# A change to a kernel

A Trainium2 kernel in raw Bass. Each change is traced through the code before it is run; then its result is given, and at the end why.

## The inputs

From the reference program:

~~~python
D_MODEL = 1024
BATCH = 1
SEQ = 256
DEPTH = 2
HEAD_DIM = 64
BLOCK_Q = 128
ROPE_THETA = 10000.0
LN_EPS = 1e-5
N_SB_HEADS = D_MODEL // (2 * HEAD_DIM)
N_DSA_HEADS = D_MODEL // (2 * HEAD_DIM)
N_IDX_HEADS = 4
IDX_DIM = 64
DSA_TOPK_MAX = 256
N_DIFF_HEADS = D_MODEL // (2 * HEAD_DIM)
DIFF_DIM = HEAD_DIM
D_FF = ((-(-8 * D_MODEL // 3)) + 255) // 256 * 256
SB_W = N_SB_HEADS * HEAD_DIM
DSA_W = N_DSA_HEADS * HEAD_DIM
EVEN_SPLITS = (SB_W, SB_W, SB_W, DSA_W, HEAD_DIM, HEAD_DIM, N_IDX_HEADS * IDX_DIM, IDX_DIM, N_IDX_HEADS)
EVEN_IN = sum(EVEN_SPLITS)
EVEN_OUT = SB_W + DSA_W
DIFF_W = N_DIFF_HEADS * 2 * DIFF_DIM
N_EVEN = (DEPTH + 1) // 2
N_ODD = DEPTH // 2
ALPHA = (2 * DEPTH) ** 0.25
BETA = (8 * DEPTH) ** -0.25
F32 = jnp.float32
DEPTH_2 = 1
N_META = 16
HGRN_HEADS = 8
HGRN_EXPAND = 128
HGRN_FDIM = HGRN_HEADS * HGRN_EXPAND
HGRN_VDIM = D_MODEL
HGRN_HEAD_V = HGRN_VDIM // HGRN_HEADS
CONV_DIM = D_MODEL
CONV_WIDTH = 3
D_FF_2 = 2816
FFN_CONV_WIDTH = 3
def setup_inputs(seed=0):
    out = dict(first_inputs(seed))
    for name, value in second_inputs(seed + 1).items():
        if name != "x":
            out[name + "_2"] = value
    return out
def setup_inputs(seed=0):
    import zlib
    import numpy as np
    out = dict(_drawn_inputs(seed))
    spreads = {}
    factors = {'lam_q1': 187.456,
     'lam_k1': 36.576,
     'lam_q2': 8.0,
     'lam_k2': 8.0,
     'subln_g': 8.0,
     'lb_param_2': 8.0,
     'attn_norm_w_2': 2.86,
     'hgrn_norm_w_2': 31.603,
     'ffn_norm_w_2': 13.736,
     'ffn_conv_b_2': 20.764,
     'final_norm_w_2': 21.499}
    for name, (base, spread) in spreads.items():
        noise = np.random.default_rng([zlib.crc32(name.encode()), seed]).standard_normal(out[name].shape)
        drawn = base * np.exp(spread * noise) if base else spread * noise
        out[name] = jnp.asarray(drawn.astype(out[name].dtype))
    for name, factor in factors.items():
        out[name] = (out[name] * factor).astype(out[name].dtype)
    return out
~~~

## The kernel

This version passes the check below. Parts that the changes do not touch are left out, as marked.

~~~python
import math
from contextlib import ExitStack
import numpy as np
import concourse.bass as bass
from concourse import mybir
F32 = mybir.dt.float32
F32R = mybir.dt.float32r
I32 = mybir.dt.int32
ALU = mybir.AluOpType
ACT = mybir.ActivationFunctionType
P = 128
D = 1024
KT = D // P
T1 = 256
META = 16
T2 = META + T1
# ... lines 17 to 20 left out
UNIT = 1024
RAW = 8
SPLIT = 4
LEAD = 3
EARLY = 4
# ... lines 26 to 34 left out
LEVELS = (64, 32, 16, 8, 4, 2, 1)
ROUND = 1.5 * 2.0 ** 23
SEGMENTS = [
# ... lines 38 to 56 left out
def starts():
    out, stream, split, acc = {}, 0, 0, 0
# ... lines 59 to 64 left out
START, SPLIT_UNITS = starts()
MOD_UNITS = SEGMENTS[0][1]
SECTIONS = 6 * DEPTH
# ... lines 68 to 79 left out
for _name, _n in [
    ("inv", 1), ("sign", 1), ("ones", P), ("ident", P), ("rot", P), ("dup", P), ("rotdup", P), ("mean", P), ("mean_v", P),
    ("tri", P), ("neg8", P), ("past", 384), ("past_neg", 384), ("causal", 256), ("level", 7 * P), ("fresh", T2),
]:
    CST[_name] = _at
# ... lines 85 to 92 stand in the diff
        c[:, CST[name]:CST[name] + value.shape[1]] = value
    i = np.arange(P)
    put("ident", np.eye(P))
    put("mean", np.full((P, P), 1.0 / D))
    put("mean_v", np.full((P, P), 1.0 / P))
# ... lines 98 to 129 left out
SPARSE_AT = (14, 14, 15, 16, 16, 17, 18, 18)
TURN_AT = (17, 17, 18, 19, 19, 20, 21, 22)
# ... lines 132 to 138 stand in the diff
def build(nc, weights, side_weights, xT, metaT, vecs, consts, positions, c_row, out):
    with ExitStack() as ctx:
        def sb(name, shape, dt=F32, on=ctx):
            return on.enter_context(nc.sbuf_tensor(name, shape, dt))
        def sem(name):
            return ctx.enter_context(nc.semaphore(name))
        raw = sb("raw", [P, RAW, UNIT])
        whi = sb("whi", [P, SPLIT, UNIT], F32R)
        wlo = sb("wlo", [P, SPLIT, UNIT], F32R)
# ... lines 148 to 152 left out
        small = sb("small", [P, 96])
# ... lines 154 to 176 left out
        big = sb("big", [P, 3, KT * T2])
        lev = sb("lev", [P, 3, KT * T2])
        beside_flat = beside[:, :, :].rearrange("p k t -> p (k t)")
# ... lines 180 to 186 stand in the diff
            return t.rearrange("p k t -> p (k t)")
        relus = [big[:, 0, 512:1024], flat(tile[:, :, :])[:, 0:1024]]
        scores = [big[:, 0, 256 * qt:256 * qt + P * (qt + 1)] for qt in range(2)]
        stick_w = [big[:, n, 1600:1984] for n in range(2)]
        stick_z = [lev[:, 0, 0:384], lev[:, 0, 384:768], flat(qkv[:, 17:19, :])[:, 0:384]]
# ... lines 192 to 222 left out
        acc = [ctx.enter_context(nc.psum_tensor(f"acc{n}", [P, 512], F32)) for n in range(4)]
        aux = [ctx.enter_context(nc.psum_tensor(f"aux{n}", [P, 512], F32)) for n in range(4)]
        deep_banks = aux + acc
        ring = [acc[0], acc[1], acc[3]]
        idx_bank = {(0, 0): acc[2], (0, 1): aux[2], (1, 0): aux[3], (1, 1): aux[0]}
        sparse_bank = [ring[(SPARSE_AT[h] + 1) % 3] if h in (1, 4, 7) else acc[2] for h in range(HEADS)]
        turn_bank = [ring[(TURN_AT[h] + 1) % 3] if h in (1, 4) else aux[3] for h in range(HEADS)]
        diff_bank = [aux[n] for n in (1, 2, 1, 2, 3, 1, 0, 2)]
# ... lines 231 to 237 stand in the diff
            idx_mm relu_done s_mm s_masked p_exp p_ready tp_mm pt_ready pv_mm o_copied o_sq
            lam_prod lam_sum lam_exp ms_mm ms_std on_f32 a_hi a_ready y_ready y_read
            sig_ready conv_out y_conv gate_act lb_diff lb_exp f_ready logf_ready dist_ready decay_ready
            k_ready level_ready pair_mm pair_read last_ready last_exp kd_ready kd_mm kd_read
            state_mm state_ready out_mm head_sq out_read mean_read head_mm head_std gate_made head_f32 head_scaled
# ... lines 243 to 249 stand in the diff
         idx_mm, relu_done, s_mm, s_masked, p_exp, p_ready, tp_mm, pt_ready, pv_mm, o_copied, o_sq,
         lam_prod, lam_sum, lam_exp, ms_mm, ms_std, on_f32, a_hi, a_ready, y_ready, y_read,
         sig_ready, conv_out, y_conv, gate_act, lb_diff, lb_exp, f_ready, logf_ready, dist_ready, decay_ready,
# ... lines 253 to 258 stand in the diff
            return vec[0:rows, VEC[name] + n:VEC[name] + n + m]
# ... lines 260 to 268 stand in the diff
        def lin(i, m, per=8):
            return m if i is None else i * per + m
        class Steps:
            def __init__(self, eng, s):
                self.eng, self.s, self.n, self.i, self.per = eng, s, 0, None, 0
# ... lines 274 to 276 left out
            def wait(self, back=0):
                self.eng.wait_ge(self.s, lin(self.i, self.n - back, self.per))
        def each(eng, n, fn, head=0, tail=0, steps=None, per=0):
# ... lines 280 to 283 left out
            if rounds:
                first = steps.n if steps else 0
# ... lines 286 to 290 left out
                if steps:
                    assert steps.n - first == per, (steps.n - first, per)
                    steps.i, steps.n = None, first + per * rounds
            for j in range(head + 8 * rounds, n):
                fn(None, j)
# ... lines 296 to 303 stand in the diff
            eng.wait_ge(acc_free[a % 4], lin(i, a // 4 + 1, 2))
        def level_tiles(n):
            return lev[:, n % 3, :].rearrange("p (k t) -> p k t", k=KT)
# ... lines 307 to 316 left out
        PAIR_AT = {name: n + 1 for n, name in enumerate(ORDER)}
# ... lines 318 to 321 left out
        SEG = {name: n for name, n, _ in SEGMENTS}
# ... lines 323 to 325 left out
        block = ctx.enter_context(nc.Block())
# ... lines 327 to 333 stand in the diff
                sp.dma_start(raw[:, 2 * s:2 * s + 2, :].rearrange("p a b -> p (a b)"), weights[chunk])\
                    .then_inc(load_done[s], 16)
            def load_constants(part, signal):
# ... lines 337 to 362 stand in the diff
                def follow(i, j):
                    sp.wait_ge(lo_ready, lin(i, split0 + 2 * j + 2))
                    load((first // 2 + j) % slots, lin(i, first // 2 + j + slots, slots))
                rounds = chunks // slots if name != "even" else 0
# ... lines 367 to 374 left out
            for n in range(0, KT, 2):
                sp.wait_ge(out_ready, n + 2)
                sp.dma_start(out[:, n:n + 2, :], x[:, n:n + 2, META:T2]).then_inc(out_stored, 16)
            sp.wait_ge(out_stored, 16 * KT // 2)
        @block.scalar
        def _(act):
            st = Steps(act, act_step)
            A = nc.scalar.activation
            def split(i, m):
# ... lines 384 to 390 stand in the diff
                    if first is not None:
                        first(j)
                    if i is not None or EARLY <= m0 + j + LEAD < SPLIT_UNITS:
                        split(i, m0 + j + LEAD)
                    fn(i, j)
                each(act, SEG[seg], unit, max(head, 4 if m0 == 0 else 0), LEAD if seg == "down2" else tail, steps, per)
            def copy_hi(H, t):
                for n in range(KT):
                    act.wait_ge(h_f32, 8 * H + n - 7)
                    A(hhi[:, n, 0:t], tile[:, n % 4, 0:t], ACT.Copy).then_inc(hhi_ready, 1)
            def norm(L, t, eps, deviations=True):
                view = x[:, :, T2 - t:T2]
                nc.scalar.preload_act_table_set("natural_log_exp_and_others")
                for pair in range(KT // 2):
                    if deviations:
                        act.wait_ge(d_ready, 4 * L + pair + 1)
                    elif L == 4:
                        act.wait_ge(x_norm, 2 * pair + 2)
# ... lines 409 to 411 left out
                    else:
                        act.wait_ge(y_read, 16 + 2 * pair + 2)
                    sq = big[:, 0, 2 * pair * t:2 * pair * t + 2 * t].rearrange("p (k t) -> p k t", k=2)
                    A(sq, view[:, 2 * pair:2 * pair + 2, :], ACT.Square).then_inc(sq_ready, 1)
# ... lines 416 to 419 left out
            def h_of_norm(L):
                H = L + 1
                act.wait_ge(affine_ready, H)
# ... lines 423 to 426 left out
            act.wait_ge(row_loaded, 16)
            A(silu_rows[0], silu_rows[0], ACT.Silu).then_inc(csilu_ready, 1)
            act.wait_ge(small_loaded, 32)
            A(small[:, 0:KT], V("c", 0, KT), ACT.Silu).then_inc(csilu_ready, 1)
            act.wait_ge(angles_ready, 1)
            A(trig[:, 0, :], tile[:, 2, 0:T1], ACT.Sin).then_inc(trig_ready, 1)
            A(trig[:, 1, :], tile[:, 3, 0:T1], ACT.Sin, scale=C("sign", 1)).then_inc(trig_ready, 1)
            act.wait_ge(lb_diff, 1)
            A(small[:, 56:72], small[:, 56:72], ACT.Exp).then_inc(lb_exp, 1)
            def first_h(n):
                act.wait_ge(first_used, len([u for u in ON_VECTOR if u < 2 * n + 2]))
                if [u for u in ON_TENSOR if u // 2 == n]:
                    act.wait_ge(mods_ready, len([u for u in ON_TENSOR if u < 2 * n + 2]))
                if n >= 4:
                    act.wait_ge(h_ready, n - 3)
                st(A(tile[:, n % 4, 0:T1], x[:, n, META:T2], ACT.Identity, scale=M(0, 1, n), bias=M(0, 0, n)))
# ... lines 443 to 452 stand in the diff
            def token_copy(n, dst, bank):
                act.wait_ge(vt_mm, n + 1)
                A(dst, bank, ACT.Copy).then_inc(vt_read, 1)
# ... lines 456 to 462 left out
            def even_first(u):
# ... lines 464 to 477 left out
                for h in at_slot(TURN_AT, u):
# ... lines 479 to 481 left out
                    A(sparse_pt[h % 2], turn_bank[h][:, 0:384], ACT.Copy).then_inc(pt_ready, 1)
                for n, (at_, k, c) in enumerate(OUTS):
                    if at_ == u:
# ... lines 485 to 487 left out
                        A(mhi[:, k, 0:T1], aux[2][:, c:c + 256], ACT.Copy).then_inc(o_hi, 1)
            def even_then(u):
                if u in (8, 9):
                    part = slice(4 * (u - 8), 4 * (u - 8) + 4)
                    A(xa[:, part, :], x[:, part, META:T2], ACT.Copy, scale=ALPHA).then_inc(xa_ready, 1)
                for h in at_slot(SPARSE_AT, u):
                    for qt in range(2):
                        n = 2 * h + qt
                        act.wait_ge(s_masked, n + 1)
                        A(sparse_s(h, qt), sparse_s(h, qt), ACT.Exp, bias=small[:, 16 + n % 8:17 + n % 8], scale=-1.0,
                          accum_out=small[:, 24 + n % 8:25 + n % 8]).then_inc(p_exp, 1)
                if 0 <= u - STICK_AT < HEADS:
# ... lines 500 to 508 left out
                    A(e, e, ACT.Ln, bias=1.0).then_inc(soft_done, 1)
            def even_unit(i, j):
                unit_done(act, None, j)
                A(qkv[:, EVEN_TILES[j], 0:T1], (ring[j % 3] if j != 3 else aux[3])[:, 0:T1], ACT.Copy).then_inc(even_read, 1)
# ... lines 513 to 515 left out
            def ffn_tiles(seg, f, t):
                _, m0, a0 = START[seg]
                def high(i, k):
                    u = 2 * k + 1
                    acc_read(act, i, a0 + u)
                    A(ahi[:, lin(i, k, 4), 0:t], tile[:, k % 4, 0:t], ACT.Copy).then_inc(a_hi, 1)
                def unit(i, j):
                    k = j // 2
                    if f == 0 and i is None and j == 1:
                        A(silu_rows[1], silu_rows[0], ACT.Copy).then_inc(row_moved, 1)
# ... lines 526 to 541 left out
            _, m0d, a0d = START["odd"]
# ... lines 543 to 597 left out
            _, m0q, a0q = START["fqv"]
# ... lines 599 to 632 left out
            _, m0c, a0c = START["conv"]
# ... lines 634 to 641 left out
            def conv_unit(i, j):
                k, r = divmod(j, 3)
                bank = acc[(a0c + j) % 4]
                if r == 0:
# ... lines 646 to 650 left out
                    A(side[:, k % 2, 0:T4], bank[:, 0:T4], ACT.Copy).then_inc(acc_free[(a0c + j) % 4], 1)
# ... lines 652 to 659 left out
                if j == 17:
                    act.wait_ge(pair_mm, PAIR_AT[5, "meta"])
                    A(level_tiles(8)[:, :, META:T2], G[:, :, META:T2], ACT.Exp).then_inc(last_exp, 1)
                    A(small[:, 80:88], G[:, :, META + P - 1], ACT.Exp).then_inc(last_exp, 1)
                if j == 20:
                    kd_tokens()
                if j == 23:
                    for n in range(2):
                        act.wait_ge(state_mm, n + 1)
                        A(state(0)[:, 512 * n:512 * n + 512], aux[n][:, :], ACT.Copy).then_inc(state_ready, 1)
            segment("conv", conv_unit, head=24)
            _, m0b, a0b = START["gb"]
            def gb_unit(i, j):
# ... lines 673 to 680 left out
                A(side[:, j % 2, 0:T3], acc[(a0b + j) % 4][:, 0:T3], ACT.Sigmoid).then_inc(acc_free[(a0b + j) % 4], 1)
            segment("gb", gb_unit, head=8)
            _, m0g, a0g = START["gates"]
            def merged_high(k):
                act.wait_ge(head_f32, k + 1)
                A(mhi[:, k, 0:T3], tile[:, 2 + k % 2, 0:T3], ACT.Copy).then_inc(o_hi, 1)
            def gate_unit(i, j):
                k, r = divmod(j, 2)
                unit_done(act, None, m0g + j)
                if r == 0:
# ... lines 691 to 694 left out
                    A(side[:, k % 2, 0:T3], acc[(a0g + j) % 4][:, 0:T3], ACT.Sigmoid).then_inc(sig_ready, 1)
# ... lines 696 to 713 left out
            _, m0f, a0f = START["ffn2"]
            def silu(i, k):
                act.wait_ge(y_conv, lin(i, k + 1, 4))
# ... lines 717 to 719 left out
            def high(i, k):
                acc_read(act, i, a0f + 2 * k + 1)
                A(ahi[:, lin(i, k, 4), 0:T1], tile[:, k % 4, 0:T1], ACT.Copy).then_inc(a_hi, 1)
            def ffn2_unit(i, j):
                k = j // 2
                if j % 2 == 0:
                    unit_done(act, i, m0f + j)
                    if k >= 2:
                        act.wait_ge(y_conv, lin(i, k - 1, 4))
# ... lines 729 to 740 left out
        def _(dve):
            st = Steps(dve, dve_step)
# ... lines 743 to 749 stand in the diff
                def unit(i, j):
                    if first is not None:
                        first(j)
                    if i is not None or EARLY <= m0 + j + LEAD < SPLIT_UNITS:
                        if m0 + j + LEAD >= SPLIT:
                            dve.wait_ge(units_done, lin(i, m0 + j + LEAD - SPLIT + 1))
                        split(i, m0 + j + LEAD)
                    fn(i, j)
                each(dve, SEG[seg], unit, max(head, 4 if m0 == 0 else 0), LEAD if seg == "down2" else tail, steps, per)
# ... lines 759 to 769 stand in the diff
                dve.wait_ge(side_used, KT * (n - 2))
            def h_tiles(H, t, make, lag=2):
                for n in range(KT + lag):
                    if n < KT:
                        if n >= 4:
                            dve.wait_ge(h_ready, 8 * H + n - 3)
                        make(n)
                    if n >= lag:
                        k = n - lag
                        dve.wait_ge(hhi_ready, 8 * H + k + 1)
                        low(hlo[:, k, 0:t], tile[:, k % 4, 0:t], hhi[:, k, 0:t]).then_inc(h_ready, 1)
            MODULATION = {1: (0, 3), 2: (1, 0), 3: (1, 3)}
            def subtract_mean(L):
                dve.wait_ge(mean_ready, L + 1)
                for pair in range(KT // 2):
                    part = x[:, 2 * pair:2 * pair + 2, META:T2]
                    mean = aux[0][:, 0:T1].unsqueeze(1).to_broadcast([P, 2, T1])
                    v.tensor_tensor(part, part, mean, ALU.subtract).then_inc(d_ready, 1)
            def prepare_affine(L):
# ... lines 789 to 791 left out
                st(v.tensor_tensor(affine[:, L, 1, :], V("ln_b", 8 * L, 8), scale, ALU.mult))
                st.wait()
# ... lines 794 to 799 stand in the diff
                dve.wait_ge(std_ready, L + 1)
                H = L + 1
                for n in range(KT + 1):
                    if n < KT:
                        if n >= 4:
                            dve.wait_ge(h_ready, 8 * H + n - 3)
                        v.scalar_tensor_tensor(tile[:, n % 4, 0:T1], x[:, n, META:T2], affine[:, L, 0, n:n + 1], rstd[:, 0:T1],
                                               ALU.mult, ALU.mult).then_inc(h_f32, 1)
                    if n >= 1:
                        k = n - 1
                        dve.wait_ge(hhi_ready, 8 * H + k + 1)
                        v.scalar_tensor_tensor(hlo[:, k, 0:T1], tile[:, k % 4, 0:T1], affine[:, L, 1, k:k + 1],
                                               hhi[:, k, 0:T1].bitcast(F32), ALU.add, ALU.subtract).then_inc(h_ready, 1)
# ... lines 813 to 853 left out
            st(v.tensor_tensor(small[:, 72:80], V("lb", 0, KT), V("lb", KT, KT), ALU.max))
            st.wait()
            v.tensor_tensor(small[:, 56:64], V("lb", 0, KT), small[:, 72:80], ALU.subtract)
            v.tensor_tensor(small[:, 64:72], V("lb", KT, KT), small[:, 72:80], ALU.subtract).then_inc(lb_diff, 1)
            dve.wait_ge(csilu_ready, 1)
# ... lines 859 to 892 stand in the diff
            best = [small[:, 40:48], small[:, 80:88]]
            assert TOPK == sum(8 * n for n in TOP_AT.values())
            def even_rope(n, tiles, doubled):
# ... lines 896 to 911 left out
                v.tensor_tensor(t_, a, b, ALU.add).then_inc(rope_done, 1)
            def index_scores():
# ... lines 914 to 918 left out
                for n in range(4):
                    for qt in range(2):
# ... lines 921 to 923 left out
                        at_ = (2 * (n % 2) + n // 2) * w
# ... lines 925 to 963 left out
            def even_first(u):
# ... lines 965 to 973 left out
                for h in at_slot(SPARSE_AT, u):
# ... lines 975 to 977 left out
                    for qt in range(2):
                        n = 2 * h + qt
                        w = P * (qt + 1)
                        v.tensor_tensor_reduce(sparse_s(h, qt), sparse_bank[h][:, P * qt:P * qt + w], scores[qt], -0.125, 3e38,
                                               ALU.add, ALU.min, small[:, 16 + n % 8:17 + n % 8]).then_inc(s_masked, 1)
# ... lines 983 to 1027 left out
            def residual_wide(seg):
                _, m0, a0 = START[seg]
                def unit(i, j):
# ... lines 1031 to 1052 left out
            def ffn_tiles(seg, f, between):
                _, m0, a0 = START[seg]
# ... lines 1055 to 1058 left out
                def unit(i, j):
# ... lines 1060 to 1100 left out
            def rope_pair(h):
                dve.wait_ge([rot_loaded0, rot_loaded1][h % 2], 64 * (h // 2 + 1))
                dve.wait_ge(rope_done, 5 + h)
                pair = qkv[:, h:h + 9:8, 0:T1]
# ... lines 1105 to 1186 left out
            _, m0q, a0q = START["fqv"]
# ... lines 1188 to 1192 left out
            def distances(n):
# ... lines 1194 to 1197 left out
                first, second, end = (Ellipsis, slice(0, b)), (Ellipsis, slice(b, 2 * b)), (Ellipsis, slice(b - 1, b))
# ... lines 1199 to 1202 left out
            def level_scale(n):
                dve.wait_ge(decay_ready, n + 1)
                m, q_, k_ = (level_blocks(n, t) for t in (level_tiles(n), Q, K))
                first, second = (Ellipsis, slice(0, LEVELS[n])), (Ellipsis, slice(LEVELS[n], 2 * LEVELS[n]))
                v.tensor_tensor(m[second], m[second], q_[second], ALU.mult)
                v.tensor_tensor(m[first], m[first], k_[first], ALU.mult).then_inc(level_ready, 1)
            def read_same(e):
                at_ = PAIR_AT["same", e]
# ... lines 1211 to 1296 left out
            _, m0c, a0c = START["conv"]
# ... lines 1298 to 1346 left out
            _, m0b, a0b = START["gb"]
# ... lines 1348 to 1366 left out
            _, m0g, a0g = START["gates"]
# ... lines 1368 to 1405 left out
            _, m0f, a0f = START["ffn2"]
# ... lines 1407 to 1441 left out
        def _(pe):
            mm = nc.tensor.matmul
# ... lines 1444 to 1452 left out
            def wide(seg, span, ready=None, before=0, tiles=1, ahead=None, head=1, of=(hhi, hlo), tail=0, first=0):
                _, m0, a0 = START[seg]
# ... lines 1455 to 1457 left out
                def first_units():
                    for j in range(first):
                        pe.wait_ge(lo_ready, m0 + j + 1)
# ... lines 1461 to 1468 left out
                def unit(i, j):
# ... lines 1470 to 1476 left out
                    pe.wait_ge(lo_ready, lin(i, m + 1))
                    if a >= 4:
                        acc_read(pe, i, a - 4)
                    for k in range(KT):
                        if j == 0 and ready is not None:
                            pe.wait_ge(ready, before + k // tiles + 1)
# ... lines 1483 to 1486 left out
            def deep(seg, f, t):
                _, m0, a_end = START[seg]
                def unit(i, j):
                    m = m0 + j
                    pe.wait_ge(lo_ready, lin(i, m + 1))
                    pe.wait_ge(a_ready, lin(i, FT * f + j + 1))
# ... lines 1493 to 1502 left out
            def keep_warm(n, bank, values):
                for _ in range(n):
                    mm(bank[:, 0:values.shape[1]], C("ones"), values, start=True, stop=True)
            def stats(L, t, deviations=True):
# ... lines 1507 to 1517 left out
                for pair in range(KT // 2):
                    pe.wait_ge(sq_ready, 4 * L + pair + 1)
                    for n in range(2 * pair, 2 * pair + 2):
                        ins = mm(aux[1][:, 0:t], C("mean"), big[:, 0, n * t:n * t + t], start=n == 0, stop=n == KT - 1)
                ins.then_inc(var_ready, 1)
                if L < 6:
                    keep_warm(6 if L == 3 else 5, aux[2], C("past", 256))
            def mod_products(unit):
# ... lines 1526 to 1533 stand in the diff
                ins = three(bank[:, 0:T1], u, k, hhi[:, k, 0:T1], hlo[:, k, 0:T1], k == 0, k == KT - 1)
                if k == KT - 1:
                    ins.then_inc(units_done, 1)
            def rotate_even(bank, tiles, reads):
# ... lines 1538 to 1541 left out
            def double_even(tr):
                mm(aux[1][:, 0:256], C("dup"), qkv[:, tr, 0:T1], start=True, stop=True)
                mm(aux[1][:, 256:512], C("rotdup"), qkv[:, tr, 0:T1], start=True, stop=True).then_inc(rope_mm, 1)
# ... lines 1545 to 1557 left out
            def sparse_scores(h):
# ... lines 1559 to 1563 left out
                else:
                    pe.wait_ge(s_masked, 2 * max(g for g in range(h) if sparse_bank[g] is acc[2]) + 2)
# ... lines 1566 to 1571 left out
            def sparse_turn(h):
# ... lines 1573 to 1575 left out
                elif h >= 2:
                    pe.wait_ge(pt_ready, max(g for g in range(h) if turn_bank[g] is aux[3]) + 1)
# ... lines 1578 to 1580 left out
            def sparse_out(h):
# ... lines 1582 to 1587 left out
                mm(o[:, P:T1], values[1], t_[:, 2 * P:3 * P], start=False, stop=True).then_inc(pv_mm, 1)
            def logits(h):
# ... lines 1590 to 1597 left out
                mm(aux[0][:, T1:384], k_[:, P:T1], q_[:, P:T1], start=True, stop=True).then_inc(z_ready, 1)
# ... lines 1599 to 1616 left out
            def even_pieces(u):
# ... lines 1618 to 1657 left out
                elif done and u <= max(at_ for at_, _, _ in OUTS):
                    pe.wait_ge(o_done, done)
                for h in at_slot(WEIGH_AT, u):
# ... lines 1661 to 1683 stand in the diff
            even_pieces(EARLY - 1)
            for u in range(EARLY, SEG["even"]):
# ... lines 1686 to 1688 left out
                pe.wait_ge(lo_ready, u + 1)
# ... lines 1690 to 1698 left out
            def half(seg, pieces, made, outs):
                m0 = START[seg][1]
                for r, (o, k) in enumerate(outs):
                    pieces(r)
                    pe.wait_ge(lo_ready, m0 + r + 1)
# ... lines 1704 to 1754 left out
            def diff_out(h):
# ... lines 1756 to 1768 left out
                mm(o[:, P:T1], diff_tok(1, h), t_[:, 2 * P:3 * P], start=False, stop=True).then_inc(pv_mm, 1)
            def diff_mean(h):
                pe.wait_ge(o_sq, h + 1)
                mm(diff_bank[h][:, 256:512], C("mean_v"), diff_sq(h), start=True, stop=True).then_inc(ms_mm, 1)
# ... lines 1773 to 1934 left out
            wide("ffn2", lambda j: (T3 - T1, T3) if j % 2 else (0, T3), h_ready, 40, first=3)
            deep("down2", 2, T1)
# ... lines 1937 to 1953 stand in the diff
                    acc_read(pool, None, a)
# ... lines 1955 to 1960 left out
                    pool.dma_start(b[to:to + 32], source[of:of + 32]).then_inc([rot_loaded0, rot_loaded1][h % 2], 16)
# ... lines 1962 to 1968 stand in the diff
            nc.gpsimd.memset(qkv[:, 0:KT, 0:T2 - T3], 0.0).then_inc(pool_step, 1)
# ... lines 1970 to 1979 left out
def kernel(**inputs):
# ... lines 1981 to 1987 left out
        return w.reshape(KT, P, P).transpose(1, 0, 2).reshape(P, UNIT) if u in ON_TENSOR else w.T
# ... lines 1989 to 1994 left out
    parts = {
# ... lines 1996 to 2003 left out
    for n in range(DEPTH):
        parts[f"ffn{n}"] = interleave(host_wide(a["w_gate"][n]), host_wide(a["w_up"][n]))
        parts[f"down{n}"] = a["w_down"][n].reshape(FT, P, UNIT)
# ... lines 2007 to 2013 stand in the diff
    side_stream = np.stack([section(n, k).T for n in range(2, SECTIONS) for k in range(KT)])
    lam = np.zeros((P, 4), np.float32)
# ... lines 2016 to 2026 left out
    vec = np.concatenate([vecs[n] for n in sorted(vecs, key=VEC.get)], 1)
    assert vec.shape == (P, NVEC)
    def by_feature(t):
# ... lines 2030 to 2036 stand in the diff
    nc = bacc.Bacc("TRN2", target_bir_lowering=False, num_devices=1)
# ... lines 2038 to 2043 left out
~~~

## The check

Each version is built for the chip and then run in the instruction-level simulator with its race detector on. The run must end, and the outputs must be finite and agree with the reference within bounds. A version can fail by a data race, a semaphore race, a deadlock, NaN or inf, wrong values, a read of memory that it has not written, or a refusal by the build. The simulator fills memory that was never written with NaN and refuses most reads of bytes that still belong to an earlier tile.

## Change 1, to the kernel above

~~~diff
--- before.py
+++ after.py
@@ -85,8 +85,14 @@
     _at += _n
 NCST = _at
 CST_PARTS = (0, CST["ident"], CST["mean"], CST["level"], NCST)
-ON_TENSOR = (9, 13)
+ON_TENSOR = (5, 7, 9, 13)
 ON_VECTOR = [u for u in range(MOD_UNITS) if u not in ON_TENSOR]
+FIRST_CHUNKS = ["m0", "m1", "w0", "m2", "m3", "w1", "m4", "m5", "m6", "m7"]
+SIDE_SLOT = [n % 5 for n in range(24)] + [n % 4 for n in range(24, 80)]
+def side_turn(n):
+    return SIDE_SLOT[:n + 1].count(SIDE_SLOT[n])
+def side_last(n):
+    return max((m for m in range(n) if SIDE_SLOT[m] == SIDE_SLOT[n]), default=None)
 def constants():
     c = np.zeros((P, NCST), np.float32)
     def put(name, value):
@@ -132,7 +138,7 @@
 WEIGH_AT = (18, 18, 19, 20, 21, 21, 22, 23)
 STICK_AT = 15
 TOP_AT = {8: 1, 9: 1, 10: 2, 11: 1, 12: 2, 13: 1}
-SIDE_AT = [1, 2, 3, 15, 16, 17, 18] + [u for u in range(19, 27) for _ in range(2)] + [27]
+SIDE_AT = [5, 5, 15, 16, 17, 18] + [u for u in range(19, 27) for _ in range(2)]
 OUTS = [(18, 4, 256), (20, 5, 256), (20, 0, 0), (21, 6, 256), (22, 1, 0), (23, 7, 256), (24, 2, 0), (26, 3, 0)]
 TWO_PI = (6.28125, 0.0019340515136718750, 2 * math.pi - 6.28125 - 0.0019340515136718750)
 PI_BELOW = 3.1415925
@@ -180,7 +186,7 @@
         def at_slot(table, u):
             return [h for h, at_ in enumerate(table) if at_ == u]
         silu_rows = [big[:, 2, 0:D], lev[:, 0, 1088:1088 + D]]
-        mod_ring = [lev[:, 1, 0:2 * D], lev[:, 2, 0:2 * D]]
+        mod_ring = [lev[:, 1, 0:D], lev[:, 1, D:2 * D], lev[:, 2, 0:D], lev[:, 2, D:2 * D], big[:, 1, 0:D]]
         def even_tok(n):
             return big[:, n, 1088:1600]
         def flat(t):
@@ -231,7 +237,7 @@
         load_done = [sem(f"load_done{n}") for n in range(RAW // 2)]
         acc_free = [sem(f"acc_free{n}") for n in range(4)]
         names = """hi_ready lo_ready units_done small_loaded cst_loaded masks_loaded levels_loaded x_loaded meta_loaded row_loaded pos_loaded act_step dve_step pool_step
-            csilu_ready row_moved first_used first_mm side_loaded0 side_loaded1 side_used mods_ready affine_ready xa_ready
+            csilu_ready row_moved last_loaded first_used first_mm side_loaded0 side_loaded1 side_loaded2 side_loaded3 side_loaded4 side_used mods_ready affine_ready xa_ready
             x_norm h_f32 hhi_ready h_ready angles_ready trig_ready
             mean_ready d_ready sq_ready var_ready std_ready vt_mm vt_read rope_mm rope_done
             rot_loaded0 rot_loaded1 xs_ready xs_done z_ready z_masked soft_done even_read sp_ready tri_done xmin_done w_ready sb_mm o_hi o_done
@@ -243,7 +249,7 @@
             qg_ready half_ready half_read out_ready out_stored""".split()
         S = {n: sem(n) for n in names}
         (hi_ready, lo_ready, units_done, small_loaded, cst_loaded, masks_loaded, levels_loaded, x_loaded, meta_loaded, row_loaded, pos_loaded, act_step, dve_step, pool_step,
-         csilu_ready, row_moved, first_used, first_mm, side_loaded0, side_loaded1, side_used, mods_ready, affine_ready, xa_ready,
+         csilu_ready, row_moved, last_loaded, first_used, first_mm, side_loaded0, side_loaded1, side_loaded2, side_loaded3, side_loaded4, side_used, mods_ready, affine_ready, xa_ready,
          x_norm, h_f32, hhi_ready, h_ready, angles_ready, trig_ready,
          mean_ready, d_ready, sq_ready, var_ready, std_ready, vt_mm, vt_read, rope_mm, rope_done,
          rot_loaded0, rot_loaded1, xs_ready, xs_done, z_ready, z_masked, soft_done, even_read, sp_ready, tri_done, xmin_done, w_ready, sb_mm, o_hi, o_done,
@@ -253,6 +259,7 @@
          k_ready, level_ready, pair_mm, pair_read, last_ready, last_exp, kd_ready, kd_mm, kd_read,
          state_mm, state_ready, out_mm, head_sq, out_read, mean_read, head_mm, head_std, gate_made, head_f32, head_scaled,
          qg_ready, half_ready, half_read, out_ready, out_stored) = (S[n] for n in names)
+        side_loaded = [side_loaded0, side_loaded1, side_loaded2, side_loaded3, side_loaded4]
         def C(name, n=P, rows=P, at=0):
             return cst[0:rows, CST[name] + at:CST[name] + at + n]
         def V(name, n=0, m=1, rows=P):
@@ -260,9 +267,16 @@
         def mod_column(unit):
             a = KT * (1 - unit % 2) + unit // 2
             return mods[:, a:a + 1], V("b_mod", a)
+        def chunk_place(name):
+            at_ = FIRST_CHUNKS.index(name)
+            return at_ % (RAW // 2), 16 * (at_ // (RAW // 2) + 1)
         def mod_place(unit):
-            place = unit if unit < RAW else unit + EARLY
-            return place % RAW, 16 * (place // RAW + 1)
+            s, loaded = chunk_place(f"m{unit // 2}")
+            return 2 * s + unit % 2, loaded
+        def raw_unit(i, m):
+            if i is None and m < EARLY:
+                return raw[:, 2 * chunk_place(f"w{m // 2}")[0] + m % 2, :]
+            return raw[:, (m + MOD_UNITS) % RAW, :]
         def M(layer, section, k, m=1):
             a = (layer * 6 + section) * KT + k
             return mods[:, a:a + m]
@@ -296,8 +310,11 @@
         def mine(i, j):
             return j if i is None else i * 8 + j
         def unit_loaded(eng, i, m):
-            c = 2 if i is None and m < EARLY else (m + MOD_UNITS) // RAW + 1
-            eng.wait_ge(load_done[((m + MOD_UNITS) % RAW) // 2], lin(i, 16 * c, 16))
+            if i is None and m < EARLY:
+                s, loaded = chunk_place(f"w{m // 2}")
+                eng.wait_ge(load_done[s], loaded)
+            else:
+                eng.wait_ge(load_done[((m + MOD_UNITS) % RAW) // 2], lin(i, 16 * ((m + MOD_UNITS) // RAW + 1), 16))
         def unit_done(eng, i, m):
             eng.wait_ge(units_done, lin(i, m + 1))
         def acc_read(eng, i, a):
@@ -327,7 +344,6 @@
         @block.sync
         def _(sp):
             sp.dma_start(vec[:, :], vecs).then_inc(small_loaded, 16)
-            sp.dma_start(silu_rows[0], c_row.partition_broadcast(P)).then_inc(row_loaded, 16)
             sp.dma_start(pos[:, :], positions.partition_broadcast(P)).then_inc(pos_loaded, 16)
             slots = RAW // 2
             def load(s, chunk):
@@ -337,26 +353,42 @@
                 a, b = CST_PARTS[part:part + 2]
                 sp.dma_start(cst[:, a:b], consts[:, a:b]).then_inc(signal, 16)
             load_constants(0, small_loaded)
-            for s in range(slots):
-                load(s, s)
-            sp.dma_start(x[:, :, META:T2], xT.rearrange("p (k t) -> p k t", k=KT)).then_inc(x_loaded, 16)
+            sp.dma_start(silu_rows[0], c_row.partition_broadcast(P)).then_inc(row_loaded, 16)
             def mods_taken(unit):
                 sp.wait_ge(first_used, len([u for u in ON_VECTOR if u < unit + 2]))
                 if [u for u in ON_TENSOR if u // 2 == unit // 2]:
                     sp.wait_ge(first_mm, len([u for u in ON_TENSOR if u < unit + 2]))
-            for c in range(RAW // 2):
-                mods_taken(2 * c)
-                load(c % slots, c + slots)
-            for c in range(EARLY // 2):
-                sp.wait_ge(lo_ready, 2 * c + 2)
-                load(c % slots, RAW // 2 + c + slots)
-            for c in range((MOD_UNITS - RAW) // 2):
-                mods_taken(RAW + 2 * c)
-                load((RAW + EARLY) // 2 % slots + c if c < 2 else c - 2, (RAW + EARLY) // 2 + c + slots)
-                if c == 0:
-                    load_constants(1, cst_loaded)
+            def load_halves(s, chunk):
+                sp.dma_start(raw[:, 2 * s, :], weights[chunk][:, 0:UNIT]).then_inc(load_done[s], 16)
+                sp.dma_start(raw[:, 2 * s + 1, :], weights[chunk][:, UNIT:2 * UNIT]).then_inc(last_loaded, 16)
+            load(0, 0)
+            load(1, 1)
+            sp.dma_start(x[:, :, META:T2], xT.rearrange("p (k t) -> p k t", k=KT)).then_inc(x_loaded, 16)
+            load(2, 2)
+            load(3, 3)
+            mods_taken(0)
+            load(0, 4)
+            mods_taken(2)
+            load(1, 5)
+            sp.wait_ge(lo_ready, 2)
+            load(2, 6)
+            mods_taken(4)
+            load(3, 7)
+            mods_taken(6)
+            load(0, 8)
+            sp.wait_ge(lo_ready, 4)
+            load_halves(1, 9)
+            load_constants(1, cst_loaded)
+            mods_taken(8)
+            load(2, 10)
+            mods_taken(10)
+            load(3, 11)
             sp.dma_start(x[:, :, 0:META], metaT.rearrange("p (k t) -> p k t", k=KT)).then_inc(meta_loaded, 16)
             load_constants(2, masks_loaded)
+            mods_taken(12)
+            load(0, 12)
+            mods_taken(14)
+            load(1, 13)
             for name, n, kind in SEGMENTS[1:]:
                 first, split0, _ = START[name]
                 chunks = min(n // 2, CHUNKS - slots - first // 2)
@@ -384,7 +416,7 @@
                 unit_loaded(act, i, m)
                 if m >= SPLIT:
                     act.wait_ge(units_done, lin(i, m - SPLIT + 1))
-                A(whi[:, m % SPLIT, :], raw[:, (m + MOD_UNITS) % RAW, :], ACT.Copy).then_inc(hi_ready, 1)
+                A(whi[:, m % SPLIT, :], raw_unit(i, m), ACT.Copy).then_inc(hi_ready, 1)
             def segment(seg, fn, head=0, steps=None, per=0, first=None, tail=0):
                 m0 = START[seg][1]
                 def unit(i, j):
@@ -443,10 +475,11 @@
                 st.wait()
                 A(hhi[:, n, 0:T1], tile[:, n % 4, 0:T1], ACT.Copy).then_inc(hhi_ready, 1)
             act.wait_ge(x_loaded, 16)
-            for n in range(EARLY):
-                first_h(n)
-            for m in range(EARLY):
-                split(None, m)
+            for pair in (0, 2):
+                first_h(pair)
+                first_h(pair + 1)
+                split(None, pair)
+                split(None, pair + 1)
             for n in range(EARLY, KT):
                 first_h(n)
             nc.scalar.preload_act_table_set("natural_log_exp_and_others")
@@ -743,7 +776,7 @@
             v = nc.vector
             def split(i, m):
                 dve.wait_ge(hi_ready, lin(i, m + 1))
-                v.tensor_tensor(wlo[:, m % SPLIT, :], raw[:, (m + MOD_UNITS) % RAW, :], whi[:, m % SPLIT, :].bitcast(F32),
+                v.tensor_tensor(wlo[:, m % SPLIT, :], raw_unit(i, m), whi[:, m % SPLIT, :].bitcast(F32),
                                 ALU.subtract).then_inc(lo_ready, 1)
             def segment(seg, fn, head=0, steps=None, per=0, first=None, tail=0):
                 m0 = START[seg][1]
@@ -759,11 +792,10 @@
             def low(dst, src, high):
                 return v.tensor_tensor(dst, src, high.bitcast(F32), ALU.subtract)
             def side_sum(n):
-                if n % 2 == 0:
-                    dve.wait_ge([side_loaded0, side_loaded1][n // 2 % 2], 16 * (n // 4 + 1))
+                dve.wait_ge(side_loaded[SIDE_SLOT[n]], 16 * side_turn(n))
                 if n == 24:
                     dve.wait_ge(row_moved, 1)
-                part = mod_ring[n // 2 % 2][:, D * (n % 2):D * (n % 2) + D]
+                part = mod_ring[SIDE_SLOT[n]]
                 v.tensor_tensor_reduce(part, part, silu_rows[n >= 24], 1.0, V("b_mod", 2 * KT + n), ALU.mult, ALU.add,
                                        mods[:, 2 * KT + n:2 * KT + n + 1]).then_inc(side_used, 1)
             def sections_made(n):
@@ -794,6 +826,9 @@
                 v.tensor_tensor(affine[:, L, 1, :], affine[:, L, 1, :], shift, ALU.add).then_inc(affine_ready, 1)
             def normalize(L, sections):
                 subtract_mean(L)
+                if L == 0:
+                    for n in range(len(SIDE_AT), 24):
+                        side_sum(n)
                 sections_made(sections)
                 prepare_affine(L)
                 dve.wait_ge(affine_ready, L + 1)
@@ -859,34 +894,45 @@
             def mod_sum(unit):
                 slot, loaded = mod_place(unit)
                 column, bias = mod_column(unit)
-                dve.wait_ge(load_done[slot // 2], loaded)
+                if unit == MOD_UNITS - 1:
+                    dve.wait_ge(last_loaded, 16)
+                else:
+                    dve.wait_ge(load_done[slot // 2], loaded)
                 v.tensor_tensor_reduce(raw[:, slot, :], raw[:, slot, :], silu_rows[0], 1.0, bias, ALU.mult, ALU.add, column)\
                     .then_inc(first_used, 1)
             def mod_taken(unit):
                 n = ON_TENSOR.index(unit)
                 column, bias = mod_column(unit)
                 dve.wait_ge(first_mm, n + 1)
-                v.tensor_tensor(column, aux[0][:, n:n + 1], bias, ALU.add).then_inc(mods_ready, 1)
+                v.tensor_tensor(column, aux[n % 3][:, 0:1], bias, ALU.add).then_inc(mods_ready, 1)
             def first_low(n):
                 dve.wait_ge(hhi_ready, n + 1)
                 low(hlo[:, n, 0:T1], tile[:, n % 4, 0:T1], hhi[:, n, 0:T1]).then_inc(h_ready, 1)
-            for unit in range(RAW):
+            for unit in range(4):
                 mod_sum(unit)
-            for n in range(EARLY):
-                first_low(n)
-            for m in range(EARLY):
-                split(None, m)
+            first_low(0)
+            first_low(1)
+            split(None, 0)
+            split(None, 1)
+            mod_sum(4)
+            mod_sum(6)
+            mod_taken(5)
+            first_low(2)
+            mod_taken(7)
+            first_low(3)
+            split(None, 2)
+            split(None, 3)
             mod_sum(8)
+            mod_taken(9)
             mod_sum(10)
-            mod_taken(9)
+            first_low(4)
             mod_sum(11)
-            first_low(4)
             mod_sum(12)
             first_low(5)
             mod_sum(14)
             mod_taken(13)
+            first_low(6)
             mod_sum(15)
-            first_low(6)
             first_low(7)
             nothing = lambda i, j: None
             masks = [C("causal", P * (qt + 1), at=P * (1 - qt)) for qt in range(2)]
@@ -1526,8 +1572,10 @@
                 slot, loaded = mod_place(unit)
                 n = ON_TENSOR.index(unit)
                 pe.wait_ge(load_done[slot // 2], loaded)
+                if n >= 3:
+                    pe.wait_ge(mods_ready, n - 2)
                 for k in range(KT):
-                    ins = mm(aux[0][:, n:n + 1], raw[:, slot, P * k:P * k + P], small[:, k:k + 1], start=k == 0, stop=k == KT - 1)
+                    ins = mm(aux[n % 3][:, 0:1], raw[:, slot, P * k:P * k + P], small[:, k:k + 1], start=k == 0, stop=k == KT - 1)
                 ins.then_inc(first_mm, 1)
             def first_products(u, k):
                 bank = (ring + [aux[3]])[u]
@@ -1661,23 +1709,30 @@
                     sparse_out(h)
                 if 0 <= u - STICK_AT - 4 < HEADS:
                     stick_sum(u - STICK_AT - 4)
+            def early_products(units, tiles):
+                for k in tiles:
+                    pe.wait_ge(h_ready, k + 1)
+                    for u in units:
+                        first_products(u, k)
             pe.wait_ge(small_loaded, 32)
-            for pair in range(0, EARLY, 2):
-                pe.wait_ge(lo_ready, pair + 2)
-                for k in range(EARLY):
-                    pe.wait_ge(h_ready, k + 1)
-                    first_products(pair, k)
-                    first_products(pair + 1, k)
+            pe.wait_ge(x_loaded, 16)
+            keep_warm(14, acc[2], C("ones"))
             pe.wait_ge(csilu_ready, 2)
+            pe.wait_ge(lo_ready, 2)
+            early_products((0, 1), (0, 1))
+            mod_products(5)
+            keep_warm(3, acc[2], C("ones"))
+            mod_products(7)
+            early_products((0, 1), (2, 3))
+            keep_warm(2, acc[2], C("ones"))
             mod_products(9)
-            for k in range(EARLY, KT):
-                pe.wait_ge(h_ready, k + 1)
-                for u in range(EARLY - 1):
-                    first_products(u, k)
-                if k == EARLY:
-                    mod_products(13)
-                elif k < KT - 1:
-                    keep_warm(3, acc[2], C("ones"))
+            pe.wait_ge(lo_ready, 4)
+            early_products((2, 3), range(EARLY))
+            early_products(range(EARLY - 1), (4,))
+            mod_products(13)
+            early_products(range(EARLY - 1), (5, 6))
+            keep_warm(2, acc[2], C("ones"))
+            early_products(range(EARLY - 1), (7,))
             for k in range(EARLY, KT):
                 first_products(EARLY - 1, k)
             pe.wait_ge(cst_loaded, 16)
@@ -1937,17 +1992,13 @@
             stats(6, T1, deviations=False)
         @block.gpsimd
         def _(pool):
-            side_loaded = [side_loaded0, side_loaded1]
-            def load_side(n):
-                pool.dma_start(mod_ring[n % 2], side_weights[n]).then_inc(side_loaded[n % 2], 16)
             def load_sides(a, b):
                 for n in range(a, b):
-                    pool.wait_ge(side_used, 2 * n - 2)
-                    load_side(n)
+                    if side_last(n) is not None:
+                        pool.wait_ge(side_used, side_last(n) + 1)
+                    pool.dma_start(mod_ring[SIDE_SLOT[n]], side_weights[n]).then_inc(side_loaded[SIDE_SLOT[n]], 16)
             pool.wait_ge(first_used, len(ON_VECTOR))
-            load_side(0)
-            load_side(1)
-            load_sides(2, 36)
+            load_sides(0, 72)
             a0d = START["odd"][2]
             def turn_pair(h):
                 for a in range(a0d + 2 * h, a0d + 2 * h + 2):
@@ -1962,7 +2013,7 @@
             for h in range(HEADS):
                 turn_pair(h)
             pool.wait_ge(o_done, 16)
-            load_sides(36, 40)
+            load_sides(72, 80)
             pool.wait_ge(x_norm, 8)
             nc.gpsimd.memset(xa[:, :, :], 0.0).then_inc(pool_step, 1)
             nc.gpsimd.memset(meta_pairs[:, :, :], 0.0).then_inc(pool_step, 1)
@@ -2007,7 +2058,8 @@
     for name, n, _ in SEGMENTS:
         assert parts[name].shape[0] == n, name
     mod, first = parts["mod"], parts["even"]
-    stream = np.concatenate([mod[:RAW], first[:EARLY], mod[RAW:], first[EARLY:]] + [parts[name] for name, _, _ in SEGMENTS[2:]])
+    begin = [{"m": mod, "w": first}[name[0]][2 * int(name[1:]):2 * int(name[1:]) + 2] for name in FIRST_CHUNKS]
+    stream = np.concatenate(begin + [first[EARLY:]] + [parts[name] for name, _, _ in SEGMENTS[2:]])
     def in_chunks(units):
         n = len(units) // 2
         return np.ascontiguousarray(units.reshape(n, 2, P, UNIT).transpose(0, 2, 1, 3)).reshape(n, P, 2 * UNIT)
@@ -2030,7 +2082,7 @@
         n = t.shape[0]
         return np.ascontiguousarray(t.T.reshape(KT, P, n).transpose(1, 0, 2)).reshape(P, KT * n)
     arrays = {
-        "weights": in_chunks(stream), "side_weights": in_chunks(side_stream), "xT": by_feature(a["x"][0]), "metaT": by_feature(a["meta_tokens_2"]),
+        "weights": in_chunks(stream), "side_weights": np.ascontiguousarray(side_stream), "xT": by_feature(a["x"][0]), "metaT": by_feature(a["meta_tokens_2"]),
         "vecs": np.ascontiguousarray(vec), "consts": constants(), "positions": a["positions"],
         "c_row": np.asarray(a["c"], np.float32),
     }
~~~

### Trace

1. Hunks in order.
- Constants: `ON_TENSOR` grows to (5, 7, 9, 13); new `FIRST_CHUNKS`, `SIDE_SLOT`, `side_turn`, `side_last`.
- `SIDE_AT`: 24 entries become 22.
- `mod_ring`: two 2048-wide buffers become five 1024-wide ones; the fifth is `big[:, 1, 0:D]`.
- Semaphores: `last_loaded`, `side_loaded2..4` added.
- `chunk_place`, `mod_place`, `raw_unit`, `unit_loaded`: new raw slots for the early chunks.
- SP: load order rewritten, the c_row load moved, `load_halves` added.
- ACT: h tiles and splits interleaved.
- DVE: `side_sum` per unit, two side sums inside `normalize(0)`, start-up reordered, `mod_taken` reads `aux[n % 3]`.
- PE: `mod_products` writes `aux[n % 3]`; start-up rewritten.
- Pool: one DMA per side unit.
- Host: stream order; `side_weights` shaped per unit.

2. Slots. With 4 slots, `chunk_place` gives m0 (0,16), m1 (1,16), w0 (2,16), m2 (3,16), m3 (0,32), w1 (1,32), m4 (2,32), m5 (3,32), m6 (0,48), m7 (1,48). SP issues `load(0,0)` through `load_halves(1, 9)` with those same slot and chunk pairs. Chunks 10 to 13 go to slots 2, 3, 0, 1. For m=4, `unit_loaded` asks slot (20%8)//2=2 for 16*(20//8+1)=48, the third load of slot 2. For m=8 it asks slot 0 for 64, the fourth. The host's `begin + [first[EARLY:]]` has 20 units, ten chunks, in that order. Fourteen chunks are loaded before the segment loop, as before (4+4+2+4), so the loop's indices stay in step.

3. Can a raw slot be overwritten while still read? ON_VECTOR is 0,1,2,3,4,6,8,10,11,12,14,15, and DVE runs its sums in exactly that order.
- m3 over m0: `first_used` 2. w1 over m1: 4.
- m4 over w0: `lo_ready` 2, by which time both splits have read it.
- m5 over m2: `first_used` 5 and `first_mm` 1 (unit 5).
- m6 over m3: 6 and 2. m7 over w1: `lo_ready` 4.
- chunk 10 over m4: 7 and 3. Chunk 11 over m5: 9.
- chunk 12 over m6: 10 and 4. Chunk 13 over m7: 12.

Every reader is counted, and each wait implies that the slot's former load had arrived.

4. Does splitting m7 over two semaphores leave a mixed count? The Trainium skill's DMA page warns that two DMAs in flight on one semaphore can satisfy a wait early. Here the first half raises `load_done[1]` to 48 and the second raises only `last_loaded`. Unit 14 waits for 48; unit 15 takes `dve.wait_ge(last_loaded, 16)`. The next increment of `load_done[1]` is behind `first_used` 12, which includes unit 15.

5. Deadlock at start-up, run in parallel.
- DVE sums 0..3 need m0, m1 and `csilu_ready`. ACT `first_h(0)`, `first_h(1)` need `first_used` 2 and 4. ACT then splits 0 and 1 from w0; DVE does lows 0, 1 and splits 0, 1, so `lo_ready` is 2 and `h_ready` is 2.
- PE runs units 0, 1 over k=0,1, then `mod_products(5)` (m2 has no predecessor), giving `first_mm` 1, and `mod_products(7)` (m3, already released), giving 2.
- DVE sums 4, 6, takes 5, and does `first_low(2)`. ACT `first_h(2)` needs `first_used` 5 and `mods_ready` 1, both available. `mod_taken(7)` then lets `first_h(3)` run at `mods_ready` 2.
- PE gets `h_ready` 3 and 4. `mod_products(9)` needs m4, behind `lo_ready` 2. DVE splits 2, 3 come from ACT's splits after `first_h(3)`; w1 needs only `first_used` 4.

No cycle so far.

6. The rest of start-up. DVE sums 8, takes 9, sums 10, then waits `hhi_ready` 5. ACT `first_h(4)` needs `first_used` 7, `mods_ready` 3 and `h_ready` 1: all earlier in DVE's order. PE reaches `h_ready` 5, then `mod_products(13)` with m6 (`load_done[0]` 48, behind `first_used` 6 and `first_mm` 2) and `mods_ready` 1. DVE sums 11, 12, low 5 (`first_used` 9), sum 14 (m7 behind `lo_ready` 4), `mod_taken(13)`. Low 6 needs `first_used` 10 and `mods_ready` 4; low 7 needs 12, reached by sum 15. It finishes.

7. PSUM banks. The skill's PSUM page says TensorE writing while VectorE accesses the same bank and quadrant raises an error. Products 5, 7, 9 use aux[0], aux[1], aux[2] and 13 returns to aux[0]. Does product 13 meet DVE's read of product 5? `if n >= 3: pe.wait_ge(mods_ready, n - 2)` waits for that read at n=3. Meanwhile PE writes acc[0], acc[1], acc[3] (`ring`), aux[3] (unit 3) and acc[2] (`keep_warm`), none of them read by DVE then. Each open accumulation has its own bank, so no start flag clears another's bits. Later aux use follows `h_ready` 8, which DVE signals after all four `mod_taken` reads.

8. Products' completeness. Units 0,1 get k=0,1, then 2,3, then 4, then 5,6, then 7. Unit 2 gets 0..3, 4, 5,6, 7. Unit 3 gets 0..3, then the closing loop's 4..7. `units_done` comes in order 0,1,2,3. Units 2 and 3 start after `lo_ready` 4. `keep_warm(14, acc[2], C("ones"))` reads constants of part 0, whose arrival is in `small_loaded` 32.

9. Side ring. Load n waits `side_last(n) + 1`: n=0..4 none; n=5 slot 0, side_used 1; n=24 slot 0, last 20, wait 21; n=27 slot 3, last 23, wait 24; n=71 last 67, wait 68; n=79 wait 76. Sums run in n order, so the count names the right reader. `16 * side_turn(n)` counts loads per slot with one in flight. Each DMA is [128,1024] on both sides.

10. Are sums 22 and 23 lost? `SIDE_AT` has 6+16=22 entries. `range(len(SIDE_AT), 24)` runs 22, 23 before `sections_made` in `normalize(0)`. Load 22 (slot 2) needs side_used 18 and load 23 (slot 3) needs 19, both long met. Sum 24 waits `row_moved`, set in the first ffn, after this. `silu_rows[0]` is still alive, since that copy reads it later.

11. Does `big[:, 1, 0:1024]` collide? Slot 4 serves n=4, 9, 14, 19 only; sum 19 is at u=25. Printed views: `even_tok(1)` starts at column 1088, `stick_w[1]` at 1600, `scores` and `relus[0]` lie in big[:, 0], the silu row in big[:, 2], and the norm's squares in big[:, 0]. None overlaps. Lines 192 to 222, where further views may stand, are left out.

12. Weighing. The start-up order, slot counts, banks and side ring all close. The riskiest new access is the fifth side buffer in `big[:, 1]`; among printed lines `even_tok`'s `1088:1600` keeps it clear, and `n % 4` from 24 on retires it. The riskiest PSUM reuse, aux[0] at n=3, is closed by `pe.wait_ge(mods_ready, n - 2)`. The forecast is a pass, with unseen views of `big` as the remaining doubt.

Verdict before the run: it passes the check (chance of passing: 77 in 100).

### Result

The version passed the check. It also gave the right result on a Trainium2 chip.

## Why change 1 passed

A near version failed with a data race:

~~~text
PsumBankConflict: PSUM bank conflict (core 0): DVE READ(aux0) and the earlier PE WRITE(aux0) both use PSUM bank 4, partitions 0-31, and nothing orders them: the earlier instruction is PE instruction #43 and engine DVE is only synchronized with PE instructions through #34.
Prior Instruction I-5859 :  PE Matmult out=[dt.float32@aux0_set+1:[[512, 128], [1, 1]]] in=[dt.float32@small_set+5:[[96, 128], [1, 1]], dt.float32@raw_set+1664:[[8192, 128], [1, 128]]] start_tensor_calc=False stop_tensor_calc=False tile_size=(128, 128) tile_position=(0, 0) 
[cut]
~~~

From that version to this one (the hunks that bear on the fault; 4 others are left out):

~~~diff
--- before.py
+++ after.py
@@ -902,5 +905,5 @@
                 column, bias = mod_column(unit)
                 dve.wait_ge(first_mm, n + 1)
-                v.tensor_tensor(column, aux[0][:, n:n + 1], bias, ALU.add).then_inc(mods_ready, 1)
+                v.tensor_tensor(column, aux[n % 3][:, 0:1], bias, ALU.add).then_inc(mods_ready, 1)
             def first_low(n):
                 dve.wait_ge(hhi_ready, n + 1)
@@ -1570,6 +1573,8 @@
                 n = ON_TENSOR.index(unit)
                 pe.wait_ge(load_done[slot // 2], loaded)
+                if n >= 3:
+                    pe.wait_ge(mods_ready, n - 2)
                 for k in range(KT):
-                    ins = mm(aux[0][:, n:n + 1], raw[:, slot, P * k:P * k + P], small[:, k:k + 1], start=k == 0, stop=k == KT - 1)
+                    ins = mm(aux[n % 3][:, 0:1], raw[:, slot, P * k:P * k + P], small[:, k:k + 1], start=k == 0, stop=k == KT - 1)
                 ins.then_inc(first_mm, 1)
             def first_products(u, k):
~~~

The easiest place to break is the interleaving of `mod_products` on PE with `mod_taken` on DVE. `first_mm` 1 releases DVE to read product 5, while PE issues `keep_warm(3, acc[2], C("ones"))` and then `mod_products(7)`, with no wait on `mods_ready`.

The near version put every product in `aux[0][:, n:n + 1]`. Its message fits exactly: the write at `aux0_set+1` is n=1, unit 7, and `raw_set+1664` is slot 1, k=5. If PE #34 is product 5's last matmul, three warming matmuls and six of product 7 give #43. The DVE read is then likely `mod_taken(5)`, of column 0. Different columns do not help: the message counts the bank, and the Trainium skill's PSUM page says two engines on one bank and quadrant collide.

Here `mm(aux[n % 3][:, 0:1], ...)` gives products 5, 7 and 9 banks of their own. Product 13 returns to aux[0] behind `pe.wait_ge(mods_ready, n - 2)`. That order also follows from PE's earlier wait for `h_ready` 5, since DVE runs `mod_taken(5)` before `first_low(4)`.

The passing kernel kept one bank safely: `first_low(4)` came after `mod_taken(9)`, and PE waited for that `h_ready` before `mod_products(13)`.

The trace in hindsight. The forecast was right. Step 7 decided it: products 5, 7 and 9 in aux[0], aux[1] and aux[2], with product 13 ordered after DVE's read of product 5. Recounted: step 2 misstates one count, since `begin` alone holds the 20 units and ten chunks, while `begin + [first[EARLY:]]` also holds the remaining even units; the chunk order it checks stands. Step 12 ranks the return to aux[0] as the riskiest PSUM reuse; the run of the near version shows that product 7 was the exposed one, and the bank change alone covers it. The wait named there holds but repeats an order that `h_ready` already gives. Step 11 rested partly on left-out lines about views of `big`; the pass settles that doubt for this version in the simulator, and the right chip result agrees.

To carry over. When PE products and VectorE reads of earlier products are newly interleaved, check order per PSUM bank and quadrant rather than per column: follow each semaphore from the read back to PE before the next write to that bank, or confirm a separate bank.
